# A change to a kernel

A Trainium2 kernel in raw Bass. Each change is traced through the code before it is run; then its result is given, and at the end why.

## The inputs

From the reference program:

~~~python
D_MODEL = 1024
BATCH = 1
SEQ = 1024
DEPTH = 1
DEC_BATCH = 8
DEC_SEQ = 4
PAST_LEN = 2048
PAGE_SIZE = 128
DH = 64
NSA_H = 8
NSA_KVH = 2
NSA_R = NSA_H // NSA_KVH
CMP_L = 32
CMP_S = 16
CMP_HID = 128
SEL_L = 64
SEL_N = 16
WIN = 512
SSD_H = 8
SSD_P = 64
SSD_INNER = SSD_H * SSD_P
SSD_G = 2
SSD_N = 64
SSD_CONV = 4
SSD_CONV_DIM = SSD_INNER + 2 * SSD_G * SSD_N
SSD_CHUNK = 128
DIL_PAIRS = ((128, 1), (512, 4), (2048, 16))
DIL_HG = 4
DIL_H = DIL_HG * len(DIL_PAIRS)
MEM_LEN = 256
MEM_H = 4
MEM_DH = 64
D_FF = 2816
FFN_CONV = 3
Q_BLOCK = 128
EPS = 1e-6
NEG = -1.0e30
FORCE_BONUS = 1.0e4
IN_SIZES = (NSA_H * DH, 6 * NSA_KVH * DH, 3 * NSA_H, SSD_INNER, SSD_CONV_DIM, SSD_H, 3 * DIL_H * DH, 3 * D_MODEL)
IN_COLS = sum(IN_SIZES)
kernel_name = 'hybrid_nsa_ssd_dilated_decoder_step'
~~~

The reference program's inputs, by name, type and shape:

~~~text
x_prompt: float32 [1, 1024, 1024]
x_sample: float32 [8, 4, 1024]
cache_nsa_kv: float32 [1, 160, 128, 4, 2, 64]
cache_nsa_win: float32 [1, 8, 512, 2, 2, 64]
state_ssm: float32 [1, 8, 8, 64, 64]
state_ssd_conv: float32 [1, 8, 3, 768]
cache_dil_w128: float32 [1, 8, 128, 2, 4, 64]
cache_dil_w512: float32 [1, 8, 512, 2, 4, 64]
cache_dil_w2048: float32 [1, 8, 2048, 2, 4, 64]
cache_mem_kv: float32 [1, 8, 256, 2, 4, 64]
state_ffn_conv: float32 [1, 8, 2, 5632]
page_table: int32 [8, 16]
mem_prompt: float32 [1, 256, 1024]
norm_g: float32 [1, 6, 1024]
w_in: float32 [1, 1024, 7968]
nsa_pe: float32 [1, 2, 32, 64]
nsa_cmp_w1: float32 [1, 2, 2048, 128]
nsa_cmp_w2: float32 [1, 2, 128, 64]
ssd_conv_w: float32 [1, 4, 768]
ssd_conv_b: float32 [1, 768]
ssd_dt_bias: float32 [1, 8]
ssd_a_log: float32 [1, 8]
ssd_d: float32 [1, 8]
ssd_norm_g: float32 [1, 512]
w_br_a: float32 [1, 512, 1024]
w_br_b: float32 [1, 512, 1024]
w_br_c: float32 [1, 256, 1024]
w_out: float32 [1, 1024, 1024]
mem_norm_g: float32 [1, 1024]
w_mq: float32 [1, 1024, 256]
w_mkv: float32 [1, 1024, 512]
w_mo: float32 [1, 256, 1024]
ffn_w_up: float32 [1, 1024, 5632]
ffn_conv_w: float32 [1, 3, 5632]
ffn_conv_b: float32 [1, 5632]
ffn_w_down: float32 [1, 2816, 1024]
~~~

## The kernel

This version passes the check below. Parts that the changes do not touch are left out, as marked.

~~~python
from contextlib import ExitStack
import numpy as np
import concourse.bass as bass
from concourse import mybir
F32 = mybir.dt.float32
I32 = mybir.dt.int32
ALU = mybir.AluOpType
ACT = mybir.ActivationFunctionType
AX = mybir.AxisListType
P = 128
D = 1024
DK = D // P
SEQ = 1024
PT = SEQ // P
DB, DT = 8, 4
NS = DB * DT
TOK = SEQ + NS
# ... lines 18 to 22 left out
NSA_H, KVH, NSA_R = 8, 2, 4
CMP_L, CMP_S, HID = 32, 16, 128
# ... lines 25 to 30 left out
DIL = ((128, 1), (512, 4), (2048, 16))
DG = 4
DILH = DG * len(DIL)
MEM = 256
DFF = 2816
FFK = DFF // P
EPS = 1e-6
# ... lines 38 to 41 left out
NSEL = -(-(PAST + DT) // SEL_L)
# ... lines 43 to 53 left out
OK = O_COLS // P
DCOL = 2 * DH + 4
# ... lines 56 to 69 left out
    def sem(self, name):
        self.sems.append(self.nc.alloc_semaphore(f"{self.name}_{name}"))
        return self.sems[-1]
def clear(nc, pool):
    for sem in Stage.used:
# ... lines 75 to 79 left out
def wide(ap, n):
    return ap.unsqueeze(2).broadcast_to([ap.shape[0], ap.shape[1], n])
class Lane:
    def __init__(self, steps, pe=None, act=None, dve=None, pool=None, sp=None):
        self.steps = steps
        self.pe, self.act, self.dve, self.pool, self.sp = pe, act, dve, pool, sp
def together(nc, *plan):
    order = sorted((start + (k + 0.5) * length / lane.steps, i)
                   for i, (lane, start, length) in enumerate(plan) for k in range(lane.steps))
    def turns(eng, programs, early=False):
        own = [program(eng) if program else iter(()) for program in programs]
        if early:
            for program in own:
                next(program, None)
        for _, i in order:
            next(own[i], None)
        done = object()
        while own:
            own = [program for program in own if next(program, done) is not done]
    with nc.Block() as block:
        @block.tensor
        def _(pe):
            turns(pe, [lane.pe for lane, _, _ in plan])
        @block.scalar
        def _(act):
            turns(act, [lane.act for lane, _, _ in plan])
        @block.vector
        def _(dve):
            turns(dve, [lane.dve for lane, _, _ in plan])
        @block.gpsimd
        def _(pool):
            clear(nc, pool)
            turns(pool, [lane.pool for lane, _, _ in plan], True)
        @block.sync
        def _(sp):
            turns(sp, [lane.sp for lane, _, _ in plan], True)
class Dense:
    RING = 4
    def __init__(self, nc, st, u_T, ins, proj, graw, parts):
        self.u_T, self.proj, self.graw, self.parts = u_T, proj, graw, parts
# ... lines 120 to 126 left out
        self.stored = [st.sem(f"stored{i}") for i in range(self.RING)]
# ... lines 128 to 130 left out
        self.first = [self.units.index((i, 0)) for i in range(len(parts))]
        landed, self.landed = [0, 0], []
        for i, (kind, _, _) in enumerate(parts):
# ... lines 134 to 137 left out
        kind, _, n = self.parts[i]
# ... lines 139 to 143 left out
        kind, _, n = self.parts[i]
# ... lines 145 to 147 left out
        kind, _, n = self.parts[i]
# ... lines 149 to 259 left out
def front_lanes(nc, st, ins, outs, u_T, x_rows, ident, ident_in, copied):
    RING = 4
# ... lines 262 to 276 left out
    turned, product, kv_copied, stored = st.sem("turned"), st.sem("product"), st.sem("kv_copied"), st.sem("stored")
    tiles += [(t * P, P, ins["mem_prompt"][0, t * P:(t + 1) * P, :], m_T, 1) for t in range(MEM // P)]
    first, second = range(n), range(n, own)
# ... lines 280 to 418 left out
        src = ins["cache_nsa_win" if name == "nsa_win" else f"cache_dil_w{w}"]
# ... lines 420 to 431 left out
    return Lane(len(moves), act=act_program)
def nsa_prompt_lane(nc, st, ins, proj, kc_T, vc, oa_T, ident):
# ... lines 434 to 455 left out
    S = [st.ps(f"S{g}", [P, 512]) for g in range(KVH)]
    T = [st.ps(f"T{i}", [P, 4, P]) for i in range(2)]
    O = [st.ps(f"O{i}", [P, P]) for i in range(2)]
    raw_in, kv_in, tab_in = [st.sem(f"raw{i}_in") for i in range(4)], st.sem("kv_in"), st.sem("tab_in")
# ... lines 460 to 464 left out
    tables, stored = st.sem("tables"), st.sem("stored")
# ... lines 466 to 575 left out
        for group, (_, _, _, out) in enumerate(preps):
# ... lines 577 to 587 left out
    def act_program(act):
        def exp(s, br):
            i = steps[s][1]
            act.wait_ge(shifted, s + 1)
            for g in range(KVH):
                x = probs[:, s % 3, g, first_col[br]:first_col[br] + width_of(i, br)]
                act.activation(x, x, ACT.Exp, scale=DH ** -0.5, bias=neg[:, s % 3, g, br:br + 1],
                               accum_out=sums[:, s % 3, g, br:br + 1]).then_inc(exped, 1)
# ... lines 596 to 612 left out
    def dve_program(dve):
        def bias(s, j):
# ... lines 615 to 671 left out
    def pool_program(pool):
        def scale(r):
# ... lines 674 to 680 left out
        for _ in range(len(preps) + 2):
# ... lines 682 to 729 left out
def dil_prompt_lane(nc, st, ins, proj, o_dil, od_T, ident):
# ... lines 731 to 745 left out
    S = [st.ps(f"S{h}", [P, 2 * P]) for h in range(2)]
# ... lines 747 to 752 left out
    tables, stored = st.sem("tables"), st.sem("stored")
# ... lines 754 to 875 left out
    def act_program(act):
        def exp(s):
            n, t = divmod(s, PT)
            act.wait_ge(shifted, s + 1)
            for h in range(2):
                x = probs[:, s % 3, h, 0:len(key_tiles(s)) * P]
                act.activation(x, x, ACT.Exp, scale=DH ** -0.5, bias=stat[:, n % 2, t, h:h + 1],
                               accum_out=stat[:, n % 2, t, 2 + h:3 + h]).then_inc(exped, 1)
# ... lines 884 to 899 left out
    def dve_program(dve):
        def bias(s):
# ... lines 902 to 939 left out
    def pool_program(pool):
        def scale(n):
# ... lines 942 to 949 left out
        for _ in range(NP + 1):
# ... lines 951 to 983 left out
        for _ in range(NP + 1):
# ... lines 985 to 1005 left out
def compress_lane(nc, st, ins, proj, kc_T, vc, ident, written):
# ... lines 1007 to 1017 left out
    bias = st.sb("bias", [P, 2])
# ... lines 1019 to 1032 left out
    stored = [st.sem("stored_k"), st.sem("stored_v")]
# ... lines 1034 to 1043 left out
    def sp_program(sp):
        def load(n, part):
            if n >= 2:
                sp.wait_ge(packs, n - 1)
            for j in part:
                page = sp.value_load(pages[0:1, n * NPAGES + j:n * NPAGES + j + 1],
                                     min_val=0, max_val=ins["cache_nsa_kv"].shape[1] - 1)
                src = ins["cache_nsa_kv"][0, bass.ds(page, 1)].rearrange("o (c l) s h d -> (o c) l (s h d)", l=CMP_S)
# ... lines 1052 to 1152 left out
    def act_program(act):
        yield
        for n in range(seqs):
            m, blocks = size(n)
            yield from copy_groups(act, n, 0)
            for s in range(2):
# ... lines 1159 to 1161 left out
                act.activation(gate[:, s, :, 0:blocks], H[s][:, :, 0:blocks], ACT.Sigmoid,
                               bias=bias[:, s:s + 1]).then_inc(gated, 1)
                yield
            for s in range(2):
                act.wait_ge(outs_copied, n * 2 + s + 1)
                dst, src = (kc_T[n, :, 0:blocks], out[:, 0, 0:blocks]) if s == 0 else (vc[n, 0:blocks, :], out[0:blocks, 1, :])
# ... lines 1168 to 1196 left out
def ssd(nc, ins, outs, proj, y_b, ident, beside):
# ... lines 1198 to 1201 left out
    with Stage(nc, "ssd") as st:
# ... lines 1203 to 1242 left out
        R = [st.ps(f"R{i}", [P, NH2, P]) for i in range(2)]
# ... lines 1244 to 1379 left out
        stored = [st.sem("stored0"), st.sem("stored1")]
# ... lines 1381 to 1639 left out
        def last_pe(pe):
# ... lines 1641 to 1644 left out
            for b in range(DB + 2):
# ... lines 1646 to 1652 left out
                if b >= 1:
# ... lines 1654 to 1658 left out
                    src = new[:, a % 2, :] if a < DB else state[:, :]
# ... lines 1660 to 1692 left out
def nsa_sample_lane(nc, st, ins, proj, kc_T, vc, o_cmp, o_sel, o_win, ident):
# ... lines 1694 to 1722 left out
    S = [st.ps(f"S{i}", [P, 512]) for i in range(2)]
# ... lines 1724 to 1733 left out
    stored = st.sem("stored")
    PG = 6
    NG = BS * KG + 1 + PG
# ... lines 1737 to 1797 left out
        for _ in range(LEAD):
# ... lines 1799 to 1866 left out
    def copy(dve, g, pairs):
        dve.wait_ge(turned, g + 1)
        for out_, src in pairs:
            mm = dve.tensor_copy(out_, src)
        mm.then_inc(copied[g % 2], 1)
# ... lines 1872 to 1883 left out
    def act_program(act):
        def exp(b, br):
            lo, hi = branch[br]
            act.wait_ge(shifted, b * 3 + br + 1)
            act.activation(sc[:, lo:hi], sc[:, lo:hi], ACT.Exp, bias=stat[:, 1, br:br + 1], scale=DH ** -0.5,
                           accum_out=stat[:, 2, br:br + 1]).then_inc(exped, 1)
# ... lines 1890 to 1904 left out
        for _ in range(LEAD):
# ... lines 1906 to 1924 left out
    def dve_program(dve):
        for _ in range(LEAD):
# ... lines 1927 to 1929 left out
        for b in range(NB):
# ... lines 1931 to 1940 left out
            def bias(u):
# ... lines 1942 to 2041 left out
def dil_sample_lanes(nc, st, ins, proj, o_dil, od_s, ident):
    NG, HD, R = len(DIL), DG * DH, 3
# ... lines 2044 to 2074 left out
    p_copied, rows_made, stored, used = (st.sem(x) for x in ("p_copied", "rows_made", "stored", "used"))
# ... lines 2076 to 2172 left out
    def pe_program(pe):
        for g in range(NG):
            n = segs(g)
            for s in range(STEPS):
# ... lines 2177 to 2185 left out
                elif B <= s < B + PAIRS:
# ... lines 2187 to 2193 left out
                    def place(b):
                        return O[b % 4 * MR:(b % 4 + 1) * MR, b // 4 * HD:(b // 4 + 1) * HD]
# ... lines 2196 to 2203 left out
    def act_program(act):
        for g in range(NG):
            for s in range(STEPS):
                if s == 2:
                    act.wait_ge(shifted, g + 1)
                    act.activation(sc[:, :], sc[:, :], ACT.Exp, bias=stat[:, g % 2, 1:2], scale=DH ** -0.5,
                                   accum_out=stat[:, g % 2, 2:3]).then_inc(exped, 1)
# ... lines 2211 to 2261 left out
def branch_weights_lane(nc, st, proj, o_dil, lse, gates):
# ... lines 2263 to 2273 left out
    def sp_program(sp):
        yield
        sp.wait_ge(cleared, 1)
        for g in range(NG):
            for pair in range(2):
                src = o_dil[g, :, pair, 2 * DH:DCOL]
# ... lines 2280 to 2315 left out
    n, NG, RING, BANKS = len(TILES), len(DIL), 4, 6
# ... lines 2317 to 2519 left out
def project_down(nc, lhs_T, weight, gain_row, x_rows, out_rows, ident, rows_out):
# ... lines 2521 to 2524 left out
    with Stage(nc, "down") as st:
        gain = st.sb("gain", [P, D])
# ... lines 2527 to 2541 left out
        stored = [st.sem("stored0"), st.sem("stored1")]
# ... lines 2543 to 2552 left out
        with nc.Block() as block:
            @block.sync
            def _(sp):
# ... lines 2556 to 2560 left out
                sp.dma_start(gain[:, :], gain_row.partition_broadcast(P)).then_inc(gain_in, 16)
# ... lines 2562 to 2605 left out
            def _(act):
                def square(i):
# ... lines 2608 to 2611 left out
                    act.activation(y[:, i % 2, 0:cols], ps[i % ring][:, 0:cols], ACT.Square,
                                   accum_out=ss[:, 0, i % ring:i % ring + 1]).then_inc(squared, 1)
                def root(i):
                    act.wait_ge(meaned, i + 1)
                    act.activation(ss[:, 2, i % ring:i % ring + 1], ss[:, 1, i % ring:i % ring + 1],
                                   ACT.Sqrt).then_inc(rooted, 1)
# ... lines 2618 to 2622 left out
            def _(dve):
# ... lines 2624 to 2630 left out
                for i, t in enumerate(order):
# ... lines 2632 to 2639 left out
                    dve.tensor_scalar(ss[:, 1, s], total, 1.0 / D, EPS, ALU.mult, ALU.add).then_inc(meaned, 1)
                    dve.wait_ge(rooted, i + 1)
                    dve.reciprocal(ss[:, 3, s], ss[:, 2, s]).then_inc(scaled, 1)
# ... lines 2643 to 2657 left out
def ffn_up(nc, ins, outs, u_T, g_T, w, w_in, taps, ident, moved, rows_out):
    quarter, half = TOK // 4, TOK // 2
    KH = DK // 2
# ... lines 2661 to 2668 left out
    cut = SEQ - 3 * quarter
    ORDER = [(p, x) for p in ("P1", "P2", "P6", "P7", "P5", "P3", "P4") for x in range(2)]
# ... lines 2671 to 2674 left out
    RING = 7
# ... lines 2676 to 2678 left out
    with Stage(nc, "ffn") as st:
        S = st.sb("S", [P, 3, KH, P])
# ... lines 2681 to 2720 left out
        def n_of(it, slot, per, add=0):
            return it * (2 * per) + (per * slot + add)
        with nc.Block() as block:
# ... lines 2724 to 2782 left out
            def _(act):
                def hold(it, slot):
                    act.wait_ge(summed, added(it, slot, "C12 s") - NA)
                    for x in range(2):
                        act.wait_ge(product, n_of(it, slot, NP, after("P1", x)))
                        act.copy(kept[:, 0, x, :], bank("P1", x)[:, 0:quarter]).then_inc(held, 1)
# ... lines 2789 to 2792 left out
                for out, src, n in windows:
                    act.dma_start(out[:, n * TURNS:, :], src[:, n * TURNS:, :]).then_inc(moved, 16)
                hold(0, 0)
                with act.Fori(0, TURNS) as it:
                    for out, src, n in windows:
                        act.dma_start(out[:, bass.ds(it * n, n), :], src[:, bass.ds(it * n, n), :]).then_inc(moved, 16)
# ... lines 2799 to 2805 left out
                for g in range(NB // 2):
                    act.wait_ge(last_turned, g + 1)
                    act.copy(last_rows[:, g * 4 * P:(g + 1) * 4 * P], ps[g % 4][0:tail, :]).then_inc(last_copied, 1)
# ... lines 2809 to 2905 left out
            def _(pool):
                clear(nc, pool)
                def weights(it, slot):
# ... lines 2909 to 2911 left out
                    pool.tensor_tensor(S[:, 1], A(slot, 0, 0), A(slot, 1, 0), ALU.subtract).then_inc(S_made, 1)
                    pool.tensor_tensor(A(slot, 1, 0), A(slot, 1, 0), A(slot, 1, 1), ALU.add).then_inc(S_made, 1)
                    pool.wait_ge(S_made, n + 2)
                    pool.tensor_tensor(S[:, 0], A(slot, 1, 0), A(slot, 0, 0), ALU.subtract).then_inc(S_made, 1)
                    pool.wait_ge(S_made, n + 3)
                    pool.tensor_tensor(S[:, 2], A(slot, 0, 1), S[:, 0], ALU.subtract).then_inc(S_made, 1)
# ... lines 2918 to 2944 left out
def tail(nc, ins, g_T, u_T, up_w, up_in, w_out_in, mem_kv, x_rows, x2, gain_cols, gain_rows, ident):
    HD, MT, RING = DG * DH, MEM // P, 5
    ORDER = [PT] + list(range(PT))
    SCALE = DH ** -0.5
    mix_T, w_out, SLOT = g_T[:, 0:DK, :], g_T[:, DK:2 * DK, 0:D], 2 * DK
    with Stage(nc, "tail") as st:
        w_mq = st.sb("w_mq", [P, DK, HD])
        w_mo = st.sb("w_mo", [P, 2, D])
        gain = st.sb("gain", [P, 2, D])
        g_raw = st.sb("g_raw", [DK, 2, P])
        g_col = st.sb("g_col", [P, 2, DK])
        y_a = st.sb("y_a", [P, D])
        y_d = st.sb("y_d", [P, D])
        x_n = st.sb("x_n", [P, D])
        u2 = st.sb("u2", [P, DK, P])
        v = st.sb("v", [P, MT, HD])
        k_T = st.sb("k_T", [P, 2, MEM])
        probs = st.sb("probs", [P, DG, MEM])
        probs_T = st.sb("probs_T", [P, DG * MT, P])
        q_T = st.sb("q_T", [P, 2, 2, P])
        q_s = st.sb("q_s", [P, 2, NS])
        o_T = st.sb("o_T", [P, 2, 2, P])
# ... lines 2967 to 2972 stand in the diff
        ss_a = st.sb("ss_a", [P, 4, PT + 1])
        ss_b = st.sb("ss_b", [P, 5, PT + 1])
        ss_d = st.sb("ss_d", [P, 4, PT + 1])
        ss_e = st.sb("ss_e", [P, 4, PT + 1])
        stat = st.sb("stat", [P, 4, DG])
        stat_s = st.sb("stat_s", [P, 4])
# ... lines 2979 to 2988 stand in the diff
        x1_made, squared_b, meaned_b, rooted_b, inverted_b, scale_made, xs_made = (
            st.sem(x) for x in ("x1_made", "squared_b", "meaned_b", "rooted_b", "inverted_b", "scale_made", "xs_made"))
        g_turned, g_copied, turned_b, copied_b, queried = (st.sem(x) for x in ("g_turned", "g_copied", "turned_b", "copied_b", "queried"))
        turned_c, copied_c, scored, shift_steps, shifted, exped, normed = (
# ... lines 2993 to 2998 stand in the diff
            st.sem(x) for x in ("squared_e", "meaned_e", "rooted_e", "inverted_e", "xn_made", "turned_d", "copied_d"))
        def slot(t):
            return g_T[0:TILES[t][1], SLOT + (t % RING if t < PT else RING), 0:D]
        def place(t):
# ... lines 3003 to 3011 stand in the diff
        def root(act, ss, i, m, meaned, rooted):
            act.wait_ge(meaned, i + 1)
            act.activation(ss[0:m, 2, i:i + 1], ss[0:m, 1, i:i + 1], ACT.Sqrt).then_inc(rooted, 1)
        def inverse(dve, ss, i, m, rooted, inverted):
            dve.wait_ge(rooted, i + 1)
            dve.reciprocal(ss[0:m, 3, i:i + 1], ss[0:m, 2, i:i + 1]).then_inc(inverted, 1)
            dve.wait_ge(inverted, i + 1)
        def first_sp(sp):
# ... lines 3020 to 3023 left out
            for i in range(2):
                sp.dma_start(gain[:, i, :], gain_rows[i].partition_broadcast(P)).then_inc(gain_in, 16)
            rows = mem_kv.rearrange("(t p) c -> p t c", p=P)
# ... lines 3027 to 3038 stand in the diff
            yield
        def first_pe(pe):
            pe.wait_ge(g_in, 32)
# ... lines 3042 to 3045 left out
            pe.wait_ge(kv_in, 32)
            for blk in range(2):
                for t in range(MT):
                    mm = pe.transpose(T_c[:, blk * MT + t, :], probs[:, t, blk * P:(blk + 1) * P], ident[:, :])
            mm.then_inc(turned_c, 1)
            yield
        def first_dve(dve):
            dve.wait_ge(g_turned, 1)
            dve.tensor_copy(g_col[:, :, :], T_b[:, 0:2, 0:DK]).then_inc(g_copied, 1)
            yield
            dve.wait_ge(turned_c, 1)
            dve.tensor_copy(k_T[:, :, :].rearrange("d b (t k) -> d (b t) k", k=P), T_c[:, :, :]).then_inc(copied_c, 1)
            yield
        first = Lane(2, first_pe, None, first_dve, first_pool, first_sp)
        def a_pe(pe):
            for i, t in enumerate(ORDER):
                r0, m = TILES[t]
                for q in range(4):
                    if i == 0:
                        pe.wait_ge(w_out_in[q], 16)
                    elif q == 0:
                        pe.wait_ge(made_a, i)
                    for k in range(2 * q, 2 * q + 2):
                        for h in range(2):
                            mm = pe.matmul(ps_a[0:m, 512 * h:512 * (h + 1)], mix_T[:, k, r0:r0 + m],
                                           w_out[:, k, 512 * h:512 * (h + 1)], start=(k == 0), stop=(k == DK - 1))
                    if q == 3:
                        mm.then_inc(out_a, 1)
# ... lines 3074 to 3076 left out
        def a_act(act):
            for i, t in enumerate(ORDER):
# ... lines 3079 to 3081 left out
                act.wait_ge(out_a, i + 1)
                if i >= 1:
                    act.wait_ge(x1_made, i)
                act.activation(y_a[0:m, :], ps_a[0:m, :], ACT.Square, accum_out=ss_a[0:m, 0, i:i + 1]).then_inc(squared_a, 1)
# ... lines 3086 to 3088 left out
        def a_dve(dve):
            dve.wait_ge(gain_in, 32)
            for i, t in enumerate(ORDER):
# ... lines 3092 to 3097 left out
                dve.scalar_tensor_tensor(y_a[0:m, :], ps_a[0:m, :], ss_a[0:m, 3, i:i + 1], gain[0:m, 0, :],
                                         ALU.mult, ALU.mult).then_inc(made_a, 1)
                yield
        lane_a = Lane(6 * (PT + 1), a_pe, a_act, a_dve)
        def b_pool(pool):
            yield
            for i, t in enumerate(ORDER):
                m = TILES[t][1]
                pool.wait_ge(x_in[place(t)[0]], 16 * place(t)[1])
                pool.wait_ge(made_a, i + 1)
                pool.tensor_tensor(slot(t), slot(t), y_a[0:m, :], ALU.add).then_inc(x1_made, 1)
                for _ in range(6):
                    yield
        def b_act(act):
            for i, t in enumerate(ORDER):
                m = TILES[t][1]
                yield
                act.wait_ge(x1_made, i + 1)
                if i >= 1:
                    act.wait_ge(queried, i)
                act.activation(u2[0:m, :, :].rearrange("p k n -> p (k n)"), slot(t), ACT.Square,
                               accum_out=ss_b[0:m, 0, i:i + 1]).then_inc(squared_b, 1)
# ... lines 3120 to 3124 left out
                if t == PT:
                    act.copy(q_s[:, :, :], T_b[:, 0:2, 0:m]).then_inc(copied_b, 1)
                else:
                    if t >= 2:
                        act.wait_ge(scored, t - 1)
                    act.copy(q_T[:, t % 2], T_b[:, 0:2, :]).then_inc(copied_b, 1)
                yield
                yield
        def b_dve(dve):
            for i, t in enumerate(ORDER):
# ... lines 3135 to 3142 left out
                else:
                    dve.tensor_scalar(ss_b[:, 4, i:i + 1], ss_b[:, 3, i:i + 1], SCALE, None, ALU.mult).then_inc(scale_made, 1)
                if i == 0:
                    dve.wait_ge(g_copied, 1)
                for j in range(2):
                    dve.wait_ge(turned_b, 2 * i + j + 1)
                    dve.tensor_tensor(u2[:, 4 * j:4 * j + 4, 0:m], T_b[:, :, 0:m], wide(g_col[:, 0, 4 * j:4 * j + 4], m),
# ... lines 3150 to 3153 left out
        def b_pe(pe):
            pe.wait_ge(g_copied, 1)
            for i, t in enumerate(ORDER):
# ... lines 3157 to 3159 left out
                src = slot(t)
                if t == PT:
                    pe.wait_ge(xs_made, 1)
                    src = probs[0:m, :, :].rearrange("p h k -> p (h k)")
                else:
                    pe.wait_ge(x1_made, i + 1)
                for j in range(2):
                    if i + j >= 1:
                        pe.wait_ge(copied_b, 3 * i + j)
                    for k in range(4):
                        c = (4 * j + k) * P
                        mm = pe.transpose(T_b[:, k, 0:m], src[:, c:c + P], ident[0:m, 0:m])
                    mm.then_inc(turned_b, 1)
                    yield
                if i == 0:
                    pe.wait_ge(mq_in, 16)
                pe.wait_ge(copied_b, 3 * i + 2)
                for c in range(2):
                    for k in range(DK):
                        mm = pe.matmul(T_b[:, c, 0:m], w_mq[:, k, c * P:(c + 1) * P], u2[:, k, 0:m], start=(k == 0), stop=(k == DK - 1))
                mm.then_inc(queried, 1)
                yield
# ... lines 3182 to 3190 stand in the diff
                if b == 0:
                    pe.wait_ge(spread, 1)
# ... lines 3193 to 3213 stand in the diff
                yield
# ... lines 3215 to 3230 stand in the diff
                if n == 0:
                    dve.wait_ge(copied_b, 3)
                    dve.wait_ge(cleared, 1)
                    for h in range(DG):
                        blk, r = h // 2, slice(h % 2 * DH, (h % 2 + 1) * DH)
                        mm = dve.tensor_copy(qz[r, blk, :, h * DT:(h + 1) * DT], q_s[r, blk, :].rearrange("d (b t) -> d b t", t=DT))
# ... lines 3237 to 3250 stand in the diff
                yield
                dve.wait_ge(exped_s, n + 1)
                dve.reciprocal(stat_s[:, 3:4], stat_s[:, 2:3]).then_inc(steps_s, 2)
# ... lines 3254 to 3307 stand in the diff
                        r = slice(half * DH, (half + 1) * DH)
                        mm = pe.matmul(S[half][:, blk * MEM:(blk + 1) * MEM], q_T[r, t % 2, blk, :], k_T[r, blk, :], start=True, stop=True)
                mm.then_inc(scored, 1)
                yield
# ... lines 3312 to 3315 left out
                for half in range(2):
                    pe.wait_ge(copied_c, group_c(t, half))
                    for blk in range(2):
                        for kt in range(MT):
                            mm = pe.transpose(T_c[:, blk * MT + kt, :], probs[:, 2 * half + blk, kt * P:(kt + 1) * P], ident[:, :])
                    mm.then_inc(turned_c, 1)
                    yield
                pe.wait_ge(copied_c, group_c(t, 2))
                for blk in range(2):
                    for half in range(2):
                        r, c = slice(half * DH, (half + 1) * DH), (2 * blk + half) * DH
                        for kt in range(MT):
                            mm = pe.matmul(T_c[r, blk, :], v[:, kt, c:c + DH], probs_T[:, (2 * half + blk) * MT + kt, :],
                                           start=(kt == 0), stop=(kt == MT - 1))
                mm.then_inc(turned_c, 1)
                yield
        def c_dve(dve):
            for t in range(PT):
# ... lines 3334 to 3336 left out
                for half in range(2):
                    mm = dve.tensor_reduce(stat[:, 0, 2 * half:2 * half + 2], S[half][:, :].rearrange("p (b k) -> p b k", k=MEM), AX.X, ALU.max)
# ... lines 3339 to 3344 left out
                dve.reciprocal(stat[:, 3, :], stat[:, 2, :]).then_inc(shift_steps, 1)
                dve.wait_ge(shift_steps, 2 * t + 2)
                dve.tensor_tensor(probs[:, :, :], probs[:, :, :], wide(stat[:, 3, :], MEM), ALU.mult).then_inc(normed, 1)
                yield
                dve.wait_ge(turned_c, group_c(t, 0) + 1)
                dve.tensor_copy(probs_T[:, 0:4, :], T_c[:, :, :]).then_inc(copied_c, 1)
# ... lines 3351 to 3353 left out
        def c_act(act):
            for t in range(PT):
# ... lines 3356 to 3358 left out
                if t >= 1:
                    act.wait_ge(turned_c, group_c(t - 1, 1) + 1)
                for half in range(2):
                    for blk in range(2):
                        h = 2 * half + blk
                        mm = act.activation(probs[:, h, :], S[half][:, blk * MEM:(blk + 1) * MEM], ACT.Exp, bias=stat[:, 1, h:h + 1],
                                            scale=ss_b[:, 4, t + 1:t + 2], accum_out=stat[:, 2, h:h + 1])
# ... lines 3366 to 3368 left out
                yield
                act.wait_ge(turned_c, group_c(t, 1) + 1)
                act.copy(probs_T[:, 4:8, :], T_c[:, :, :]).then_inc(copied_c, 1)
# ... lines 3372 to 3392 stand in the diff
                    yield
                pe.wait_ge(xn_made, i + 1)
                pe.wait_ge(made_d, i + 1)
                for k in range(DK):
                    mm = pe.transpose(ps_d[:, k, 0:m], x_n[0:m, k * P:(k + 1) * P], ident[0:m, 0:m])
# ... lines 3398 to 3404 stand in the diff
                if i >= 1:
                    act.wait_ge(x2_made, i)
                act.activation(y_d[0:m, :], ps_d[0:m, :, :].rearrange("p k n -> p (k n)"), ACT.Square,
                               accum_out=ss_d[0:m, 0, i:i + 1]).then_inc(squared_d, 1)
                root(act, ss_d, i, m, meaned_d, rooted_d)
# ... lines 3410 to 3415 left out
                act.activation(x_n[0:m, :], slot(t), ACT.Square, accum_out=ss_e[0:m, 0, i:i + 1]).then_inc(squared_e, 1)
                root(act, ss_e, i, m, meaned_e, rooted_e)
                yield
# ... lines 3419 to 3425 stand in the diff
                yield
                inverse(dve, ss_d, i, m, rooted_d, inverted_d)
                dve.scalar_tensor_tensor(y_d[0:m, :], ps_d[0:m, :, :].rearrange("p k n -> p (k n)"), ss_d[0:m, 3, i:i + 1], gain[0:m, 1, :],
# ... lines 3429 to 3431 left out
                mean(dve, ss_e, i, m, squared_e, meaned_e)
                yield
                inverse(dve, ss_e, i, m, rooted_e, inverted_e)
                dve.tensor_scalar(x_n[0:m, :], slot(t), ss_e[0:m, 3, i:i + 1], None, ALU.mult).then_inc(xn_made, 1)
                yield
                dve.wait_ge(turned_d, i + 1)
                for j in range(2):
                    dve.tensor_tensor(u_T[:, 4 * j:4 * j + 4, r0:r0 + m], ps_d[:, 4 * j:4 * j + 4, 0:m],
                                      wide(g_col[:, 1, 4 * j:4 * j + 4], m), ALU.mult).then_inc(copied_d, 1)
# ... lines 3441 to 3447 stand in the diff
                pool.wait_ge(made_d, i + 1)
                pool.tensor_tensor(slot(t), slot(t), y_d[0:m, :], ALU.add).then_inc(x2_made, 1)
                for _ in range(4):
# ... lines 3451 to 3457 stand in the diff
                sp.wait_ge(x2_made, i + 1)
                sp.dma_start(x2(t), slot(t)).then_inc(stored[s], 16)
                yield
                yield
                if t + RING < PT:
                    sp.wait_ge(stored[s], 16 * use)
# ... lines 3464 to 3475 stand in the diff
    ("nsa_win_prompt", (1, 1, WIN, 2, KVH, DH)), ("nsa_win_sample", (1, DB, WIN, 2, KVH, DH)),
    ("ssm_prompt", (1, 1, SH, SP, SN)), ("ssm_sample", (1, DB, SH, SP, SN)),
    ("ssd_conv_prompt", (1, 1, SCONV - 1, SCD)), ("ssd_conv_sample", (1, DB, SCONV - 1, SCD)),
# ... lines 3479 to 3481 left out
    ("mem_kv_prompt", (1, 1, MEM, 2, DG, DH)),
    ("ffn_conv_prompt", (1, 1, 2, 2 * DFF)), ("ffn_conv_sample", (1, DB, 2, 2 * DFF)),
]
def decoder_step(nc, ins, outs):
# ... lines 3486 to 3489 left out
    proj = scratch("proj", [TOK, C_MG])
    kc_T, vc = scratch("kc_T", [DB + 1, P, P]), scratch("vc", [DB + 1, P, P])
    o_cmp, o_sel, o_win = (scratch(n, [TOK, NSA_H * DH]) for n in ("o_cmp", "o_sel", "o_win"))
    y_b = scratch("y_b", [TOK, SIN])
    o_dil = scratch("o_dil", [len(DIL), TOK, 2, DCOL])
    moved = nc.alloc_semaphore("caches_moved")
    const = Stage(nc, "const")
    ident = const.sb("ident", [P, P])
# ... lines 3498 to 3505 left out
    def gain(i):
        return ins["norm_g"][0, i].rearrange("(k p) -> k p", p=P)
    mem_kv = outs["mem_kv_prompt"][0, 0].rearrange("m s h d -> m (s h d)")
    x2 = scratch("x2", [TOK, D])
# ... lines 3510 to 3519 left out
    graw = scratch("graw", [3, D, TOK])
    with Stage(nc, "mixer") as part:
        u_T = part.sb("u_T", [P, DK, TOK])
# ... lines 3523 to 3526 left out
        with Stage(nc, "d") as d_st:
            dense = Dense(nc, d_st, u_T, ins, proj, graw, parts)
            with Stage(nc, "front") as own_f, Stage(nc, "cmp") as own:
                normed = own_f.sem("normed")
                norm, memory = front_lanes(nc, own_f, ins, outs, u_T, x_rows, ident, ident_in, normed)
# ... lines 3532 to 3547 left out
    with Stage(nc, "feed") as part:
# ... lines 3549 to 3553 left out
        with Stage(nc, "gates") as inner:
            o_T = inner.sb("o_T", [P, OK, TOK])
            merge_branches(nc, ins, proj, graw, o_cmp, o_sel, o_win, oa_T, od_s, od_T, y_b, ident, lse, gates, o_T, g_T[:, 0:DK, :], taps,
                           g_T[:, DK:2 * DK, 0:D], w_out_in)
        with Stage(nc, "up") as inner:
            u_T = inner.sb("u_T", [P, DK, TOK])
# ... lines 3560 to 3570 left out
def constants():
# ... lines 3572 to 3605 left out
    blk = np.arange(NSEL)[None]
# ... lines 3607 to 3609 left out
    _, t, h = (a.reshape(-1, 1) for a in np.indices((DB, DT, DG)))
# ... lines 3611 to 3649 left out
~~~

## The check

Each version is built for the chip and then run in the instruction-level simulator with its race detector on. The run must end, and the outputs must be finite and agree with the reference within bounds. A version can fail by a data race, a semaphore race, a deadlock, NaN or inf, wrong values, a read of memory that it has not written, or a refusal by the build. The simulator fills memory that was never written with NaN and refuses most reads of bytes that still belong to an earlier tile.

## Change 1, to the kernel above

~~~diff
--- before.py
+++ after.py
@@ -2967,6 +2967,7 @@
         o_s = st.sb("o_s", [P, 2, NS])
         kvs = up_w[:, :, :, :, :].rearrange("p s k a c -> p (s k a c)").rearrange("p (j t c) -> p j t c", j=4, t=MT)
         ks_T = st.sb("ks_T", [P, 2, 2, MEM])
+        late_kvs = [mix_T[:, j, 0:MT * 2 * HD].rearrange("p (t c) -> p t c", t=MT) for j in range(4)]
         qz = st.sb("qz", [P, 2, DB, 32])
         px = st.sb("px", [P, MEM])
         px_T = st.sb("px_T", [P, MT, P])
@@ -2979,10 +2980,11 @@
         ps_a = st.ps("ps_a", [P, D])
         ps_d = st.ps("ps_d", [P, DK, P])
         S = [st.ps(f"S{i}", [P, 512]) for i in range(2)]
+        T_s, S_s = ps_a[:, 0:512].rearrange("p (b k) -> p b k", k=P), ps_a[:, 512:512 + MEM]
         T_b = st.ps("T_b", [P, 4, P])
         T_c = st.ps("T_c", [P, 4, P])
         gain_in, g_in = st.sem("gain_in"), st.sem("g_in")
-        mq_in, mo_in, kv_in, kvs_in = st.sem("mq_in"), st.sem("mo_in"), st.sem("kv_in"), [st.sem(f"kvs_in{i}") for i in range(4)]
+        mq_in, mo_in, kv_in, kvs_in = st.sem("mq_in"), st.sem("mo_in"), st.sem("kv_in"), [st.sem(f"kvs_in{i}") for i in range(DB)]
         x_in, stored = [st.sem(f"x_in{i}") for i in range(RING + 1)], [st.sem(f"stored{i}") for i in range(RING + 1)]
         out_a, squared_a, meaned_a, rooted_a, inverted_a, made_a = (
             st.sem(x) for x in ("out_a", "squared_a", "meaned_a", "rooted_a", "inverted_a", "made_a"))
@@ -2993,6 +2995,7 @@
             st.sem(x) for x in ("turned_c", "copied_c", "scored", "shift_steps", "shifted", "exped", "normed"))
         cleared, spread, scored_s, shifted_s, exped_s, normed_s, steps_s = (
             st.sem(x) for x in ("cleared", "spread", "scored_s", "shifted_s", "exped_s", "normed_s", "steps_s"))
+        turned_s, copied_s, sample_steps = st.sem("turned_s"), st.sem("copied_s"), st.sem("sample_steps")
         out_d, squared_d, meaned_d, rooted_d, inverted_d, made_d, x2_made = (
             st.sem(x) for x in ("out_d", "squared_d", "meaned_d", "rooted_d", "inverted_d", "made_d", "x2_made"))
         squared_e, meaned_e, rooted_e, inverted_e, xn_made, turned_d, copied_d = (
@@ -3003,9 +3006,11 @@
             return (t % RING, t // RING + 1) if t < PT else (RING, 1)
         def load_x(sp, t):
             sp.dma_start(slot(t), x_rows(t)).then_inc(x_in[place(t)[0]], 16)
+        def own_kv(b):
+            return kvs[:, b] if b < 4 else late_kvs[b - 4]
         def load_own(sp, b):
             src = ins["cache_mem_kv"][0, b].rearrange("(k j) s h d -> j k (s h d)", j=P)
-            sp.dma_start(kvs[:, b % 4], src).then_inc(kvs_in[b % 4], 16)
+            sp.dma_start(own_kv(b), src).then_inc(kvs_in[b], 16)
         def mean(dve, ss, i, m, squared, meaned):
             dve.wait_ge(squared, i + 1)
             dve.tensor_scalar(ss[0:m, 1, i:i + 1], ss[0:m, 0, i:i + 1], 1.0 / D, EPS, ALU.mult, ALU.add).then_inc(meaned, 1)
@@ -3027,12 +3032,12 @@
             sp.dma_start(probs[:, 0:MT, :], rows[:, :, 0:HD]).then_inc(kv_in, 16)
             sp.dma_start(v[:, :, :], rows[:, :, HD:2 * HD]).then_inc(kv_in, 16)
             sp.dma_start(w_mq[:, :, :], ins["w_mq"][0].rearrange("(k p) n -> p k n", p=P)).then_inc(mq_in, 16)
-            for b in range(4):
-                load_own(sp, b)
             load_x(sp, 1)
             sp.dma_start(w_mo[:, :, :], ins["w_mo"][0].rearrange("(k p) n -> p k n", p=P)).then_inc(mo_in, 16)
             for t in range(2, RING):
                 load_x(sp, t)
+            for b in range(4):
+                load_own(sp, b)
             yield
         def first_pool(pool):
             pool.memset(qz[:, :, :, :], 0.0).then_inc(cleared, 1)
@@ -3182,9 +3187,9 @@
                 yield
         lane_b = Lane(6 * (PT + 1), b_pe, b_act, b_dve, b_pool)
         def group_s(n, x):
-            return 1 + 6 * n + x
+            return 6 * n + x
         def group_c(t, x):
-            return 13 + 3 * t + x
+            return 1 + 3 * t + x
         def s_pe(pe):
             def score(n, j):
                 b = 4 * n + j
@@ -3193,21 +3198,24 @@
                 if n == 1 and j == 0:
                     pe.wait_ge(exped_s, 1)
                 for blk in range(2):
-                    mm = pe.matmul(S[0][32 * j:32 * (j + 1), 0:MEM], qz[:, blk, b, :], ks_T[:, j % 2, blk, :],
+                    mm = pe.matmul(S_s[32 * j:32 * (j + 1), :], qz[:, blk, b, :], ks_T[:, j % 2, blk, :],
                                    start=(blk == 0), stop=(blk == 1))
                 mm.then_inc(scored_s, 1)
             for n in range(2):
                 for j in range(4):
-                    pe.wait_ge(copied_c, group_s(n, j))
+                    if n + j >= 1:
+                        pe.wait_ge(copied_s, group_s(n, j))
+                    else:
+                        pe.wait_ge(made_a, PT + 1)
                     if j >= 1:
                         score(n, j - 1)
-                    pe.wait_ge(kvs_in[j], 16 * (n + 1))
+                    pe.wait_ge(kvs_in[4 * n + j], 16)
                     for blk in range(2):
                         for kt in range(MT):
-                            mm = pe.transpose(T_c[:, blk * MT + kt, :], kvs[:, j, kt, blk * P:(blk + 1) * P], ident[:, :])
-                    mm.then_inc(turned_c, 1)
+                            mm = pe.transpose(T_s[:, blk * MT + kt, :], own_kv(4 * n + j)[:, kt, blk * P:(blk + 1) * P], ident[:, :])
+                    mm.then_inc(turned_s, 1)
                     yield
-                pe.wait_ge(copied_c, group_s(n, 4))
+                pe.wait_ge(copied_s, group_s(n, 4))
                 score(n, 3)
                 yield
                 yield
@@ -3215,16 +3223,16 @@
                 yield
                 pe.wait_ge(normed_s, n + 1)
                 for kt in range(MT):
-                    mm = pe.transpose(T_c[:, kt, :], px[:, kt * P:(kt + 1) * P], ident[:, :])
-                mm.then_inc(turned_c, 1)
-                yield
-                pe.wait_ge(copied_c, group_s(n, 5))
+                    mm = pe.transpose(T_s[:, kt, :], px[:, kt * P:(kt + 1) * P], ident[:, :])
+                mm.then_inc(turned_s, 1)
+                yield
+                pe.wait_ge(copied_s, group_s(n, 5))
                 for j in range(4):
                     for blk in range(2):
                         for kt in range(MT):
-                            mm = pe.matmul(T_c[:, blk, 16 * j:16 * (j + 1)], kvs[:, j, kt, HD + blk * P:HD + (blk + 1) * P],
+                            mm = pe.matmul(T_s[:, blk, 16 * j:16 * (j + 1)], own_kv(4 * n + j)[:, kt, HD + blk * P:HD + (blk + 1) * P],
                                            px_T[:, kt, 32 * j:32 * j + 16], start=(kt == 0), stop=(kt == MT - 1))
-                mm.then_inc(turned_c, 1)
+                mm.then_inc(turned_s, 1)
                 yield
         def s_dve(dve):
             for n in range(2):
@@ -3237,14 +3245,14 @@
                     mm.then_inc(spread, 1)
                 for j in range(4):
                     if j % 2 == 0:
-                        dve.wait_ge(turned_c, group_s(n, j) + 1)
+                        dve.wait_ge(turned_s, group_s(n, j) + 1)
                         if 4 * n + j >= 2:
                             dve.wait_ge(scored_s, 4 * n + j - 1)
-                        dve.tensor_copy(ks_T[:, 0].rearrange("d b (t k) -> d (b t) k", k=P), T_c[:, :, :]).then_inc(copied_c, 1)
+                        dve.tensor_copy(ks_T[:, 0].rearrange("d b (t k) -> d (b t) k", k=P), T_s[:, :, :]).then_inc(copied_s, 1)
                     yield
                 yield
                 dve.wait_ge(scored_s, 4 * n + 4)
-                dve.tensor_reduce(stat_s[:, 0:1], S[0][:, 0:MEM], AX.X, ALU.max).then_inc(steps_s, 1)
+                dve.tensor_reduce(stat_s[:, 0:1], S_s[:, :], AX.X, ALU.max).then_inc(steps_s, 1)
                 dve.wait_ge(steps_s, 3 * n + 1)
                 dve.tensor_scalar(stat_s[:, 1:2], stat_s[:, 0:1], -SCALE, None, ALU.mult).then_inc(shifted_s, 1)
                 yield
@@ -3254,54 +3262,51 @@
                 dve.wait_ge(steps_s, 3 * n + 3)
                 dve.tensor_scalar(px[:, :], px[:, :], stat_s[:, 3:4], None, ALU.mult).then_inc(normed_s, 1)
                 yield
-                dve.wait_ge(turned_c, group_s(n, 4) + 1)
-                dve.tensor_copy(px_T[:, :, :], T_c[:, 0:MT, :]).then_inc(copied_c, 1)
+                dve.wait_ge(turned_s, group_s(n, 4) + 1)
+                dve.tensor_copy(px_T[:, :, :], T_s[:, 0:MT, :]).then_inc(copied_s, 1)
                 yield
                 yield
         def s_act(act):
             for n in range(2):
                 for j in range(4):
                     if j % 2 == 1:
-                        act.wait_ge(turned_c, group_s(n, j) + 1)
+                        act.wait_ge(turned_s, group_s(n, j) + 1)
                         if 4 * n + j >= 2:
                             act.wait_ge(scored_s, 4 * n + j - 1)
-                        act.copy(ks_T[:, 1].rearrange("d b (t k) -> d (b t) k", k=P), T_c[:, :, :]).then_inc(copied_c, 1)
+                        act.copy(ks_T[:, 1].rearrange("d b (t k) -> d (b t) k", k=P), T_s[:, :, :]).then_inc(copied_s, 1)
                     yield
                 yield
                 yield
                 act.wait_ge(shifted_s, n + 1)
                 if n >= 1:
-                    act.wait_ge(turned_c, group_s(0, 4) + 1)
-                act.activation(px[:, :], S[0][:, 0:MEM], ACT.Exp, bias=stat_s[:, 1:2], scale=SCALE, accum_out=stat_s[:, 2:3]).then_inc(exped_s, 1)
-                yield
-                yield
-                yield
-                act.wait_ge(turned_c, group_s(n, 5) + 1)
+                    act.wait_ge(turned_s, group_s(0, 4) + 1)
+                act.activation(px[:, :], S_s[:, :], ACT.Exp, bias=stat_s[:, 1:2], scale=SCALE, accum_out=stat_s[:, 2:3]).then_inc(exped_s, 1)
+                yield
+                yield
+                yield
+                act.wait_ge(turned_s, group_s(n, 5) + 1)
                 for h in range(DG):
                     blk, r = h // 2, slice(h % 2 * DH, (h % 2 + 1) * DH)
                     mm = act.copy(o_s[r, blk, 16 * n:16 * (n + 1)].rearrange("d (j t) -> d j t", t=DT),
-                                  T_c[r, blk, 0:64].rearrange("d (j x) -> d j x", j=4)[:, :, h * DT:(h + 1) * DT])
-                mm.then_inc(copied_c, 1)
+                                  T_s[r, blk, 0:64].rearrange("d (j x) -> d j x", j=4)[:, :, h * DT:(h + 1) * DT])
+                mm.then_inc(copied_s, 1)
                 yield
         def s_sp(sp):
             yield
-            for _ in range(10):
-                yield
-            sp.wait_ge(turned_c, group_s(0, 5) + 1)
+            sp.wait_ge(out_a, PT + 1)
             for b in range(4, DB):
                 load_own(sp, b)
+            yield
             for _ in range(10):
                 yield
-            sp.wait_ge(turned_c, group_s(1, 5) + 1)
+            sp.wait_ge(turned_s, group_s(0, 5) + 1)
             for m in range(2):
                 load_up(sp, ins, up_w, up_in, m, m)
         lane_s = Lane(20, s_pe, s_act, s_dve, None, s_sp)
         def c_pe(pe):
             for t in range(PT):
                 pe.wait_ge(copied_b, 3 * (t + 1) + 3)
-                if t == 0:
-                    pe.wait_ge(exped_s, 2)
-                else:
+                if t >= 1:
                     pe.wait_ge(exped, t)
                 for blk in range(2):
                     for half in range(2):
@@ -3372,21 +3377,21 @@
                 yield
                 act.wait_ge(turned_c, group_c(t, 2) + 1)
                 if t >= 2:
-                    act.wait_ge(out_d, t)
+                    act.wait_ge(out_d, t - 1)
                 act.copy(o_T[:, t % 2], T_c[:, 0:2, :]).then_inc(copied_c, 1)
                 yield
         lane_c = Lane(7 * PT, c_pe, c_act, c_dve)
         def d_pe(pe):
             pe.wait_ge(mo_in, 16)
-            for i, t in enumerate(ORDER):
+            for i, t in enumerate(range(PT)):
                 m = TILES[t][1]
-                pe.wait_ge(copied_c, 13 if t == PT else group_c(t, 2) + 1)
+                pe.wait_ge(copied_c, group_c(t, 2) + 1)
                 if i >= 1:
                     pe.wait_ge(copied_d, 2 * i)
                 flat = ps_d[:, :, :].rearrange("p k n -> p (k n)")
                 for k in range(2):
                     for h in range(2):
-                        o = o_s[:, k, :] if t == PT else o_T[:, t % 2, k, :]
+                        o = o_T[:, t % 2, k, :]
                         mm = pe.matmul(flat[0:m, 512 * h:512 * (h + 1)], o, w_mo[:, k, 512 * h:512 * (h + 1)], start=(k == 0), stop=(k == 1))
                 mm.then_inc(out_d, 1)
                 for _ in range(6):
@@ -3398,7 +3403,7 @@
                 mm.then_inc(turned_d, 1)
                 yield
         def d_act(act):
-            for i, t in enumerate(ORDER):
+            for i, t in enumerate(range(PT)):
                 m = TILES[t][1]
                 yield
                 act.wait_ge(out_d, i + 1)
@@ -3419,7 +3424,7 @@
                 yield
                 yield
         def d_dve(dve):
-            for i, t in enumerate(ORDER):
+            for i, t in enumerate(range(PT)):
                 r0, m = TILES[t]
                 yield
                 mean(dve, ss_d, i, m, squared_d, meaned_d)
@@ -3441,7 +3446,7 @@
                 yield
         def d_pool(pool):
             yield
-            for i, t in enumerate(ORDER):
+            for i, t in enumerate(range(PT)):
                 m = TILES[t][1]
                 for _ in range(3):
                     yield
@@ -3451,7 +3456,7 @@
                     yield
         def d_sp(sp):
             yield
-            for i, t in enumerate(ORDER):
+            for i, t in enumerate(range(PT)):
                 s, use = place(t)
                 for _ in range(4):
                     yield
@@ -3464,12 +3469,83 @@
                     sp.wait_ge(xn_made, i + 1)
                     load_x(sp, t + RING)
                 yield
-            for t in ORDER[1:]:
-                if t + RING >= PT:
-                    sp.wait_ge(stored[place(t)[0]], 16 * place(t)[1])
+            for t in range(PT - RING, PT):
+                sp.wait_ge(stored[place(t)[0]], 16 * place(t)[1])
+        rows_e, flat_e, T_e = slice(0, NS), ps_a[0:NS, :], ps_a[:, :].rearrange("p (k n) -> p k n", n=P)
+        def e_pe(pe):
+            pe.wait_ge(copied_s, group_s(1, 5) + 1)
+            for k in range(2):
+                for h in range(2):
+                    mm = pe.matmul(flat_e[:, 512 * h:512 * (h + 1)], o_s[:, k, :], w_mo[:, k, 512 * h:512 * (h + 1)],
+                                   start=(k == 0), stop=(k == 1))
+            mm.then_inc(sample_steps, 1)
+            for _ in range(6):
+                yield
+            pe.wait_ge(sample_steps, 12)
+            for k in range(DK):
+                mm = pe.transpose(T_e[:, k, 0:NS], y_a[rows_e, k * P:(k + 1) * P], ident[0:NS, 0:NS])
+            mm.then_inc(sample_steps, 1)
+            yield
+        def e_act(act):
+            yield
+            act.wait_ge(sample_steps, 1)
+            act.wait_ge(x1_made, PT + 1)
+            act.activation(y_a[rows_e, :], flat_e, ACT.Square, accum_out=ss_d[rows_e, 0, PT:PT + 1]).then_inc(sample_steps, 1)
+            act.wait_ge(sample_steps, 3)
+            act.activation(ss_d[rows_e, 2, PT:PT + 1], ss_d[rows_e, 1, PT:PT + 1], ACT.Sqrt).then_inc(sample_steps, 1)
+            yield
+            yield
+            yield
+            act.wait_ge(sample_steps, 7)
+            act.activation(y_a[rows_e, :], slot(PT), ACT.Square, accum_out=ss_e[rows_e, 0, PT:PT + 1]).then_inc(sample_steps, 1)
+            act.wait_ge(sample_steps, 9)
+            act.activation(ss_e[rows_e, 2, PT:PT + 1], ss_e[rows_e, 1, PT:PT + 1], ACT.Sqrt).then_inc(sample_steps, 1)
+            yield
+            yield
+            yield
+        def e_dve(dve):
+            yield
+            dve.wait_ge(sample_steps, 2)
+            dve.tensor_scalar(ss_d[rows_e, 1, PT:PT + 1], ss_d[rows_e, 0, PT:PT + 1], 1.0 / D, EPS, ALU.mult, ALU.add).then_inc(sample_steps, 1)
+            yield
+            dve.wait_ge(sample_steps, 4)
+            dve.reciprocal(ss_d[rows_e, 3, PT:PT + 1], ss_d[rows_e, 2, PT:PT + 1]).then_inc(sample_steps, 1)
+            dve.wait_ge(sample_steps, 5)
+            dve.scalar_tensor_tensor(y_a[rows_e, :], flat_e, ss_d[rows_e, 3, PT:PT + 1], gain[rows_e, 1, :],
+                                     ALU.mult, ALU.mult).then_inc(sample_steps, 1)
+            yield
+            yield
+            dve.wait_ge(sample_steps, 8)
+            dve.tensor_scalar(ss_e[rows_e, 1, PT:PT + 1], ss_e[rows_e, 0, PT:PT + 1], 1.0 / D, EPS, ALU.mult, ALU.add).then_inc(sample_steps, 1)
+            yield
+            dve.wait_ge(sample_steps, 10)
+            dve.reciprocal(ss_e[rows_e, 3, PT:PT + 1], ss_e[rows_e, 2, PT:PT + 1]).then_inc(sample_steps, 1)
+            dve.wait_ge(sample_steps, 11)
+            dve.tensor_scalar(y_a[rows_e, :], slot(PT), ss_e[rows_e, 3, PT:PT + 1], None, ALU.mult).then_inc(sample_steps, 1)
+            yield
+            dve.wait_ge(sample_steps, 13)
+            for j in range(2):
+                dve.tensor_tensor(u_T[:, 4 * j:4 * j + 4, SEQ:TOK], T_e[:, 4 * j:4 * j + 4, 0:NS],
+                                  wide(g_col[:, 1, 4 * j:4 * j + 4], NS), ALU.mult).then_inc(sample_steps, 1)
+            yield
+        def e_pool(pool):
+            for _ in range(4):
+                yield
+            pool.wait_ge(sample_steps, 6)
+            pool.tensor_tensor(slot(PT), slot(PT), y_a[rows_e, :], ALU.add).then_inc(sample_steps, 1)
+            yield
+        def e_sp(sp):
+            for _ in range(5):
+                yield
+            sp.wait_ge(sample_steps, 7)
+            sp.dma_start(x2(PT), slot(PT)).then_inc(stored[RING], 16)
+            yield
+            yield
             sp.wait_ge(stored[RING], 16)
-        lane_d = Lane(7 * (PT + 1), d_pe, d_act, d_dve, d_pool, d_sp)
-        together(nc, (first, 0, 0.9), (lane_a, 0.1, 9), (lane_b, 1.1, 9), (lane_s, 1.87, 1.2), (lane_c, 3.1, 8), (lane_d, 3.15, 9))
+        lane_e = Lane(7, e_pe, e_act, e_dve, e_pool, e_sp)
+        lane_d = Lane(7 * PT, d_pe, d_act, d_dve, d_pool, d_sp)
+        together(nc, (first, 0, 0.9), (lane_a, 0.1, 9), (lane_b, 1.1, 9), (lane_c, 3.1, 8), (lane_s, 9.15, 1.9),
+                 (lane_d, 4.15, 8), (lane_e, 11.1, 1))
 OUTS = [
     ("y_prompt", (1, SEQ, D)), ("y_sample", (DB, DT, D)),
     ("nsa_kv_prompt", (1, 1, SEQ, 4, KVH, DH)), ("nsa_kv_sample", (1, DB, DT, 4, KVH, DH)),
~~~

### Trace

1. The diff in order.
- `late_kvs`: four views of `mix_T` rows 0..3, columns 0:1024.
- `T_s`, `S_s`: views of `ps_a` columns 0:512 and 512:768. `kvs_in` grows from 4 to 8 semaphores. `turned_s`, `copied_s`, `sample_steps` are new.
- `own_kv`, `load_own`: destination `kvs` for b<4, `late_kvs` otherwise. `first_sp` issues those loads last.
- `group_s` is `6n+x`, `group_c` is `1+3t+x`. Lane s moves from `T_c`/`S[0]` to `T_s`/`S_s`, and from `turned_c`/`copied_c` to its own pair.
- `s_sp`: late loads after `out_a`, then `load_up` after the first sample group.
- `c_pe` drops `exped_s`. `c_act` waits `out_d, t - 1`. Lane d covers only t=0..7.
- Lane e does the sample tile on `ps_a`, `y_a`, `o_s`, `slot(PT)`. The plan times change.

2. Views. `MT * 2 * HD` = 2·2·256 = 1024, under the row's 1056. `mix_T` is rows 0..7 of `g_T`, `w_out` rows 8..15, and `slot` uses 16..21 (22 rows in all). So `late_kvs` touches neither `w_out` nor x tiles. The source `j k (s h d)` is [128,2,512], matching the destination. `ps_a` is 4096 bytes per partition: `T_s` fills its first bank and `S_s` 1 KiB of the second. PSUM stays 2+2+2+1+1 = 8 banks.

3. Could a late load overwrite `mix_T` while lane a multiplies? `sp.wait_ge(out_a, PT + 1)` needs nine increments, each on the last matmul of a tile. The Trainium skill's TensorE page says matmuls complete in program order, so nine means every reader of `mix_T` has ended. Closed.

4. Does that wait stall SP in front of something lane a needs? `a_act` at i=8 waits `x1_made` 8, tile t=6, whose x load comes from d_sp at t=1. Lane d now starts at 4.15 with 1/7 per step, so the loads for t=5,6,7 sit before about 7.3 on SP. The s_sp block sits at 9.15+0.0475 = 9.1975. Everything feeding `out_a` is earlier, so no cycle arises.

5. `load_up` overwrites `up_w`, which is `kvs`. It waits `turned_s` ≥ group_s(0,5)+1 = 6, the O matmul of n=0. At n=1 `own_kv(4..7)` reads `mix_T`. The old bytes are finished. In steps: s_sp's early turn takes its first yield, step 0 loads, steps 1..10 are the ten yields, and step 11 waits; PE produces 6 at step 9.

6. Counts of lane s, n=0. PE j=0 waits `made_a` 9 and transposes: turned 1. DVE waits 1, copies: copied 1. PE j=1 waits copied 1, scores 0, turned 2; ACT makes copied 2. j=2: DVE waits `scored_s` 1, met. j=3 gives copied 4. PE waits 4 and scores 3. DVE waits scored 4, reduces (`steps_s` 1); ACT exponentiates; DVE takes `steps_s` to 3, `normed_s` 1. PE: turned 5; DVE waits group_s(0,4)+1 = 5: copied 5. PE waits 5: turned 6; ACT waits 6: copied 6. n=1 starts at copied 6 and ends at 12. `kvs_in[4n+j]` gets exactly one 16 each. Each wait has one producer chain.

7. Bank conflicts in lane s. `made_a` 9 is the last DVE read of `ps_a`, and its ACT square precedes it through the mean and root. PE writes bank 0 only after the matching `copied_s`. Scores go to bank 1; score(1,0) waits `exped_s` 1, which follows the DVE reduce. The reduce and the exp are separated by `shifted_s`. The four score groups use separate quadrants, and the O groups in bank 0 close one by one, so a `start` clearing bits harms no open sum.

8. `score` reads `qz`; `spread` comes from DVE at n=0, after `copied_b` 3 and `cleared`. `q_s` has one writer, the PT branch of `b_act`, so its later use at 9.2 still finds the values.

9. Lane c. `first_pe`/`first_dve` make turned_c and copied_c 1. For t=0: PE half 0 waits copied 1, turned 2, DVE waits 2, copied 2; half 1 turned 3, copied 3; O turned 4, copied 4. t=1 begins at group_c(1,0)=4; t=7 ends at 25. Removed `exped_s` 2 protected `S[0]`, which lane s no longer touches. `probs` at t=0 was used for the kv rows and the scaled sample x; the exp follows `scored`, which follows `copied_b` 6 and so the transposes of tile i=0. Closed for what is printed; lines 3356 to 3358 are left out.

10. `o_T[:, t % 2]` at t=2 replaces tile 0, read by the first d matmul: `out_d` 1 = t-1. At t=7 tile 5 is the sixth: 6. Right. Would ACT wait for a later PE item? c's t=2 copy lies near 6.03; d's tile 0 matmul near 4.22. No.

11. Lane d, i=t. PE waits `copied_c` 4+3t, issued on ACT at 3.1+t+6.5/7, before 4.22+t. `copied_d` 2i, `made_d`, `xn_made` and `x2_made` all share the new index. `ss_d`/`ss_e` columns 0..7 leave column 8 for lane e. Final waits t=3..7 ask 16,16,32,32,32 of slots 3,4,0,1,2, which matches the stores.

12. Lane e counts. PE step 0: 1. ACT step 1: waits 1, gives 2; DVE step 1: waits 2, gives 3; ACT waits 3, gives 4. DVE step 2: 5, 6. Pool's early turn takes one of four yields, so at step 3 it waits 6, gives 7. ACT step 4: 8; DVE: 9; ACT: 10. DVE step 5: 11, 12. PE step 6: waits 12, gives 13. DVE: waits 13. SP's early turn puts its wait for 7 at step 4. Every value is produced in an earlier step or in an acyclic step, and the increments form one chain, so no wait can be met by a stranger.

13. Memory of lane e. Matmuls on `ps_a` wait `copied_s` 12, after which `T_s` and `S_s` have no reader. Writing `y_a` could meet b_pool's last read: `act.wait_ge(x1_made, PT + 1)` closes that. Pool reads `y_a` before 7, ACT rewrites after 7, DVE rewrites after 10, PE reads after 12. `T_e` is written after DVE's read of `flat_e` (6). `slot(PT)` is only read after 7, SP's store included. `u_T` SEQ:TOK is apart from lane d's columns. `w_mo` was awaited by PE in d, `gain` by DVE in a. Shapes: `o_s` [128,32] against [128,512] gives [32,512] in one bank; transposes give [128,32]. GpSimd touches only SBUF.

14. Placement: lane s ends at 11.05, lane e begins at 11.1; PE's first s step (9.1975) follows all of lane a (before 9.1). b_pool's i=8 near 9.18 needs `made_a` 9, also earlier. No backward dependency appears.

15. Weighing: no fault found. The riskiest access is the late kv load over `mix_T`, closed by `sp.wait_ge(out_a, PT + 1)`; next is `y_a` in lane e, closed by `x1_made`. Left-out waits in lanes c and d are the remaining doubt. The forecast is that the check will be passed.

Verdict before the run: it passes the check (chance of passing: 86 in 100).

### Result

The version passed the check.

## Why change 1 passed

A near version deadlocked:

~~~text
DeadlockException: Deadlock detected!
simulate(): machine quiescent with 17 timeline(s) still parked — deadlock:
  core 0 I-21918: parked on SemWait { wait: SyncWait { sync_type: semaphore, id: 188, ant_name: Some("tail_x1_made"), wait_mode: sem_ge_imm, wait_value: Some(7), wait_reg: None }, receive_overhead_ns: 12 }
  core 0 I-22466: parked on SemWait { wait: SyncWait { sync_type: semaphore, id: 188, ant_name: Some("tail_x1_made"), wait_mode: sem_ge_imm, wait_value: Some(7), wait_reg: None }, receive_overhead_ns: 4 }
[cut]
~~~

From that version to this one:

~~~diff
--- before.py
+++ after.py
@@ -3293,4 +3293,5 @@
                 yield
         def s_sp(sp):
+            yield
             sp.wait_ge(out_a, PT + 1)
             for b in range(4, DB):
~~~

The easiest place to break was SP's order. `sp.wait_ge(out_a, PT + 1)` needs all nine lane a tiles, and SP itself must first issue some of their x loads.

`turns(sp, ..., True)` runs every SP program to its first `yield` before any step is placed. With the added `yield`, that early turn ends before the wait, which then lands at 9.15 + 0.0475 = 9.1975. `d_sp` issues `load_x(sp, t + RING)` for t=0, 1, 2 by about 7.1.

In the near version the early turn reached the wait itself, so it stood on SP ahead of every `d_sp` load. `first_sp` loads no x tile beyond t=4. Pool then raises `x1_made` for i=0 to 5 (the sample tile and t=0 to 4) and stops at 6, because t=5 never arrives. `out_a` cannot reach 9, so SP waits for ever. The message shows two instructions parked on `tail_x1_made` with value 7. They are likely the `x1_made, i + 1` waits at i=6.

The rule comes from the code: each engine's queue follows `together`'s order, on SP and Pool with the early turn included.

On a chip. No chip run of this version is shown, and a pass in the simulator leaves that open.

The trace in hindsight. Step 4 decided it: it asked whether the `out_a` wait stalls SP before something lane a needs, and placed that wait at 9.1975, behind the loads for t=5, 6, 7. Step 5 named the early turn's first yield, the very line the near version lacked. The trace did not say what happens without it. The result settles the doubt of steps 9 and 15 about left-out waits in lanes c and d as far as the simulator goes; step 9 rested partly on lines 3356 to 3358.

To carry over. When a blocking wait is added to an in-order queue built by interleaved generators, check where the first `yield` puts it, and whether work that feeds the awaited semaphore is issued later on that same queue.
